# A change to a kernel

A Trainium2 kernel in Tile. Each change is traced through the code before it is run; then its result is given, and at the end why.

## The inputs

From the reference program:

~~~python
D_MODEL = 1024
BATCH = 1
SEQ = 1024
DEPTH = 1
CTX_LEN = 256
GRID_W = 64
D_CONV = 1024
CONV_W = 3
N_HEADS = 8
DK = 64
DV = 128
D_MLSTM = N_HEADS * DV
D_FF = 4 * D_MODEL
CHUNK = 128
N_DIR = 2
N_BRANCH = 2
EPS = 1e-6
STATE_SPLITS = (N_HEADS * DK, D_MLSTM, N_DIR * N_HEADS, N_DIR * N_HEADS)
REST_SPLITS = (N_HEADS * DK, D_MLSTM, D_CONV, D_CONV, D_CONV, N_BRANCH * D_MODEL)
COL_SPLITS = STATE_SPLITS + REST_SPLITS
D_IN = sum(COL_SPLITS)
N_STATE_COLS = sum(STATE_SPLITS)
COL_OFFSETS = tuple(np.cumsum(COL_SPLITS)[:-1].tolist())
STATE_OFFSETS = tuple(np.cumsum(STATE_SPLITS)[:-1].tolist())
F_GATE_OFFSET = N_HEADS * DK + D_MLSTM + N_DIR * N_HEADS
kernel_name = "hybrid_conv_mlstm_prefix_dit"
_drawn_inputs = setup_inputs
def setup_inputs(seed: int = 0) -> dict:
    key = jax.random.key(seed)
    ks = jax.random.split(key, 20)
    def nrm(k, shape, s):
        return jax.random.normal(k, shape, jnp.float32) * s
    b_in = nrm(ks[7], (DEPTH, D_IN), 0.02)
    b_in = b_in.at[:, F_GATE_OFFSET:F_GATE_OFFSET + N_DIR * N_HEADS].add(
        jnp.tile(jnp.linspace(3.0, 6.0, N_HEADS), N_DIR))
    return {
        "x": nrm(ks[0], (BATCH, SEQ, D_MODEL), 1.0),
        "c": nrm(ks[1], (BATCH, D_MODEL), 1.0),
        "ctx": nrm(ks[2], (BATCH, CTX_LEN, D_MODEL), 1.0),
        "c_ctx": nrm(ks[3], (D_MODEL,), 1.0),
        "w_mod": nrm(ks[4], (DEPTH, D_MODEL, 6 * D_MODEL), 0.5 * D_MODEL ** -0.5),
        "b_mod": nrm(ks[5], (DEPTH, 6 * D_MODEL), 0.02),
        "norm1_w": 1.0 + nrm(ks[6], (DEPTH, D_MODEL), 0.02),
        "w_in": nrm(ks[8], (DEPTH, D_MODEL, D_IN), D_MODEL ** -0.5),
        "b_in": b_in,
        "conv_w": nrm(ks[9], (DEPTH, CONV_W, D_CONV), 0.5),
        "mlstm_norm_w": 1.0 + nrm(ks[10], (DEPTH, D_MLSTM), 0.02),
        "w_conv_out": nrm(ks[11], (DEPTH, D_CONV, D_MODEL), D_CONV ** -0.5),
        "w_mlstm_out": nrm(ks[12], (DEPTH, D_MLSTM, D_MODEL), D_MLSTM ** -0.5),
        "w_out": nrm(ks[13], (DEPTH, D_MODEL, D_MODEL), D_MODEL ** -0.5),
        "norm2_w": 1.0 + nrm(ks[14], (DEPTH, D_MODEL), 0.02),
        "w_ff1": nrm(ks[15], (DEPTH, D_MODEL, D_FF), D_MODEL ** -0.5),
        "w_ff2": nrm(ks[16], (DEPTH, D_FF, D_MODEL), D_FF ** -0.5),
        "final_norm_w": 1.0 + nrm(ks[17], (D_MODEL,), 0.02),
    }
def setup_inputs(seed=0):
    import zlib
    import numpy as np
    out = dict(_drawn_inputs(seed))
    spreads = {}
    factors = {'ctx': 24.792,
     'c_ctx': 27.344,
     'norm1_w': 6.798,
     'mlstm_norm_w': 64.0,
     'norm2_w': 48.784,
     'final_norm_w': 8.045,
     'w_mlstm_out': 3.082}
    for name, (base, spread) in spreads.items():
        noise = np.random.default_rng([zlib.crc32(name.encode()), seed]).standard_normal(out[name].shape)
        drawn = base * np.exp(spread * noise) if base else spread * noise
        out[name] = __import__('jax').numpy.asarray(drawn.astype(out[name].dtype))
    for name, factor in factors.items():
        out[name] = (out[name] * factor).astype(out[name].dtype)
    return out
~~~

## The kernel

This version passes the check below. Parts that the changes do not touch are left out, as marked.

~~~python
from contextlib import ExitStack
import concourse.bass as bass
import concourse.tile as tile
from concourse import mybir
from concourse._compat import with_exitstack
F32 = mybir.dt.float32
F32R = mybir.dt.float32r
AF = mybir.ActivationFunctionType
ALU = mybir.AluOpType
PSUM = bass.MemoryType.PSUM
P = 128
D = 1024
KT = 8
T = 1024
TT = 8
NCTX = 2
H = 8
NF = 32
EPS = 1e-6
NPG = 37
NPG2 = 4
PUMP = 1300.0
F32N = (1, 2, 3, 4, 5, 8)
LO_G = (1, 4, 5, 6, 9, 11, 12, 15)
ORDER = (
    "x0 m0 x2 h0 m1 x3 o1 h3 o0 x1 n3 m2 m3 m4 h2 n2 o3 h1 r0 n1 o4 o2 y0 n0 r1 y1 c0 m6 f0 m5 m7 m9 o5 o6 f1 u0 r2 m8 y2 c1 "
    "f2 u1 o9 w0 o7 j1 c2 r3 o8 y3 u2 r4 m10 w1 z0 y4 c3 j0 m11 o11 f3 f4 j2 f5 f6 z1 c4 u3 g0 m12 m13 o10 m15 u4 g1 o13 r5 "
    "g2 y5 j4 m14 c5 o12 x7 o15 u5 r6 h7 o14 j3 r7 y6 c6 v0 y7 v1 x4 h4 u6 b0 j5 f7 x6 g3 c7 u7 n7 v2 x5 h6 j7 j6 g4 g5 h5 b1 "
    "g6 g7 x9 b2 x8 e0 n4 t1 n6 n5 f10 u10 f11 f12 t2 j10 u11 s1 f13 f14 t0 u14 u12 j12 s2 f15 h8 f16 u15 n8 g10 f17 j11 t3 "
    "u13 h9 j15 C0 s0 u17 n9 g11 u16 j13 g12 j14 f20 f21 g13 f22 f23 j17 s3 u20 j16 t5 g14 u21 g15 f24 s5 f25 f26 u25 u22 t4 "
# ... lines 31 to 37 stand in the diff
COLS = {}
_off = 0
for _name, _n in (("unit_b", NUNIT), ("n1", 8), ("n2", 8), ("mn", 8), ("cw", 24), ("bmod", 48), ("c2", 16)):
    COLS[_name] = (_off, _n)
    _off += _n
NCOL = _off
CST = {}
_off = 0
for _name, _n in (("ident", 128), ("mask", 256), ("ones", 128), ("ident2", 128), ("flip", 128), ("dsel", 128), ("t2", 64), ("tri", 256), ("e", 8), ("sel", 16), ("selt", 128), ("selc", 16), ("selct", 32), ("ec", 2), ("comb", 2)):
    if _name == "ident2":
        NCST0 = _off
    CST[_name] = (_off, _n)
    _off += _n
NCST = _off
@with_exitstack
def tile_block(ctx: ExitStack, tc: tile.TileContext, x, cx, w_mod1, w_mod, w_v0, w_v, w_unit, w_conv, w_mls, w_o, w_f1, w_f2, cols_d, rows_d, cst_d, out):
    nc = tc.nc
    pinned = [False]
    class Engine:
        def __init__(self, e):
            self.e = e
# ... lines 59 to 66 left out
    V, A, G, PE, SY = Engine(nc.vector), Engine(nc.scalar), Engine(nc.gpsimd), Engine(nc.tensor), nc.sync
    cpool = ctx.enter_context(tc.tile_pool(name="cpool", bufs=1))
    dpool = ctx.enter_context(tc.tile_pool(name="dpool", bufs=1, space=bass.MemoryType.DRAM))
    pg = ctx.enter_context(tc.tile_pool(name="pg", bufs=NPG))
    ws = ctx.enter_context(tc.tile_pool(name="ws", bufs=2))
    def dma(dst, src, pin=True):
        i = SY.dma_start(dst, src)
        if pin:
            tc.keep_in_program_order(i)
    uid = [0]
    def nm(s):
        uid[0] += 1
        return f"{s}_{uid[0]}"
    def page(shape, dt=F32, name="pg"):
        return pg.tile(shape, dt, tag="pg", name=nm(name))
    def half(name):
        return ws.tile([P, 512], F32, tag="half", name=nm(name), bufs=4)
# ... lines 84 to 94 left out
    ident, flip = C("ident"), C("flip")
    mask = C("mask").rearrange("p (d t) -> p d t", d=2)
    def split(src, hi, lo, eng_hi=None, eng_lo=None, pin=False):
        p, pinned[0] = pinned[0], pinned[0] or pin
        V.tensor_copy(hi, src) if eng_hi is V else A.activation(hi, src, AF.Copy)
        (eng_lo or G).tensor_tensor(lo, src, hi.bitcast(F32), op=ALU.subtract)
        pinned[0] = p
    def load_w_now(src, eng_lo=None, eng_hi=None):
        n = 1024
        st = ws.tile([P, n], F32, tag="wst", name=nm("wst"))
        dma(st, src, pin=False)
        hi = ws.tile([P, n], F32R, tag="whi", name=nm("whi"))
        lo = ws.tile([P, n], F32R, tag="wlo", name=nm("wlo"))
        split(st, hi, lo, eng_hi, eng_lo)
        return hi, lo
    stream, ready = [], []
    def fetch(n=1):
        while stream and len(ready) < n:
            ready.append(load_w_now(*stream.pop(0)))
    def take():
        fetch(1)
        w = ready.pop(0)
        fetch(1)
        return w
# ... lines 119 to 132 left out
    def keep(f):
        def call(*a, **kw):
            p, pinned[0] = pinned[0], True
            f(*a, **kw)
            pinned[0] = p
        return call
# ... lines 139 to 147 left out
    def bank(tag="g"):
        if tag == "g":
            pool = psg
            if psg2:
                pool = (psg, psg2[0])[turn[0] % 8 > 2]
                turn[0] += 1
            return pool.tile([P, 512], F32, tag="g", name=nm("psg"))
        return psm.tile([P, 512], F32, tag=tag, name=nm("ps" + tag), bufs=2 if tag == "o" else 1)
# ... lines 156 to 169 left out
    def wide(st, eng_hi=None, eng_lo=None):
        hi, lo = page([P, 1024], F32R, "whi"), page([P, 1024], F32R, "wlo")
        split(st, hi, lo, eng_hi, eng_lo, pin=True)
        return hi, lo
    def load_wide(src, **kw):
        st = page([P, 1024], name="wst")
        dma(st, src)
        return wide(st, **kw)
    def load_wide_s(src, **kw):
        st = ws.tile([P, 1024], F32, tag="wst", name=nm("wst"))
        dma(st, src)
        return wide(st, **kw)
    dma(cst0, cst_d[:, :NCST0])
    def rstd_of(xt, scratch):
        ss = ws.tile([P, 1], F32, tag="ss", name=nm("ss"))
        keep(A.activation)(scratch, xt, AF.Square, accum_out=ss)
        sd = ws.tile([P, 1], F32, tag="sd", name=nm("sd"))
        A.activation(sd, ss, AF.Sqrt, bias=eps_c, scale=1.0 / D)
        rs = ws.tile([P, 1], F32, tag="rs", name=nm("rs"))
        V.reciprocal(rs, sd)
        return rs
    def transposed(tiles, k):
        b = bank(("m0", "o", "m1", "o")[k % 4])
        for j, t in enumerate(tiles):
            PE.transpose(b[:, j * P : (j + 1) * P], xs[t][:, k * P : (k + 1) * P], ident)
        return b[:, : len(tiles) * P]
    comb = ws.tile([4, 2], F32, tag="comb", name="comb", bufs=1)
    dma(comb, cst_d[0:4, CST["comb"][0] : CST["comb"][0] + 2])
    mcol = bank("u")
# ... lines 199 to 201 left out
    def mod_load(n):
        w = page([P, 1024], name="wmod")
        dma(w, w_mod1[n // 2, n % 2])
        if n in F32N:
            return [(sil4, w)]
        hi, lo = [page([P, 1024], F32R, t_) if n % 2 else ws.tile([P, 1024], F32R, tag=t_, name=nm(t_)) for t_ in ("whi", "wlo")]
        A.activation(hi, w, AF.Copy)
        lows["o", n] = lambda: (G if n in LO_G else V).tensor_tensor(lo, w, hi.bitcast(F32), op=ALU.subtract)
        return [(silr, hi), (silr, lo)]
    def mod_rows(k):
        b = bank("o")[0:4, 0:256]
        for n in (2 * k, 2 * k + 1):
            ops = loads.pop(n)
            for j in range(4):
                for i, (a, w_) in enumerate(ops):
                    PE.matmul(b, a[:, 4 * (n % 2) + j, :], w_[:, j * 256 : j * 256 + 256], start=n % 2 == 0 and j == 0 and i == 0, stop=n % 2 == 1 and j == 3 and i == len(ops) - 1)
        return b
    def mod_cols(k, r):
        for s_ in range(2):
            PE.matmul(mcol[:, 4 * k + 2 * s_ : 4 * k + 2 * s_ + 2], r[:, s_ * P : (s_ + 1) * P], comb, start=True, stop=True)
        V.tensor_tensor(mod1[:, :, :, k], mcol[:, 4 * k : 4 * k + 4].rearrange("p (s v) -> p v s", s=2), bmod1[:, :, k][:, None, :].to_broadcast([P, 2, 2]), op=ALU.add)
        V.tensor_scalar(mod1[:, :, 1, k], mod1[:, :, 1, k], 1.0, col("n1", k), op0=ALU.add, op1=ALU.mult)
    hh_ = [page([P, T], F32R, "hh") for _ in range(KT)]
    hl_ = [page([P, T], F32R, "hl") for _ in range(KT)]
    def modulate(src, hi, sh, sc, i, keep=None):
        tmp = keep if keep is not None else half("mtmp")[:, : src.free_size()]
        if i % 2 and keep is None:
            A.activation(tmp, src, AF.Identity, bias=sh, scale=sc)
        else:
            V.tensor_scalar(tmp, src, sc, sh, op0=ALU.mult, op1=ALU.add)
        if hi is not None:
            A.activation(hi, tmp, AF.Copy)
        return tmp
    def modulate_split(src, hi, lo, sh, sc, i, keep=None):
        tmp = modulate(src, hi, sh, sc, i, keep)
        if hi is not None:
            (G if i % 2 else V).tensor_tensor(lo, tmp, hi.bitcast(F32), op=ALU.subtract)
    def cs_(k):
        return slice((k % 4) * 256, (k % 4) * 256 + 256)
    PASS = ((0, 0), (0, 1), (1, 0))
    def gemm_unit(w, act, rate=1.0):
        o = [bank(), bank()]
        for hf in range(2):
            for k in range(KT):
                for i, (a, b) in enumerate(PASS):
                    PE.matmul(o[hf], w[a][:, k * P : (k + 1) * P], act[b][k][:, hf * 512 : hf * 512 + 512], start=k == 0 and i == 0, stop=k == KT - 1 and i == 2)
                pump(650 * rate)
        return o
    hT = (hh_, hl_)
    def gemm_k(w, act, hf, o, k):
        for i, (a, b) in enumerate(PASS):
            for w_, o_ in zip(w, o):
                PE.matmul(o_, w_[a][:, k * P : (k + 1) * P], act[b][k][:, hf * 512 : hf * 512 + 512], start=k == 0 and i == 0, stop=k == KT - 1 and i == 2)
    def gemm_half(w, act, hf, o):
        for k in range(KT):
            gemm_k(w, act, hf, o, k)
    kb8 = cpool.tile([P, 4], F32, name="kb8")
    V.tensor_scalar(kb8, col("unit_b", U_K, 4), 0.125, None, op0=ALU.mult)
    def evac_k(p, kT, o, hf):
        A.activation(kT[:, hf * 512 : hf * 512 + 512], o, AF.Identity, bias=kb8[:, p : p + 1], scale=0.125)
    def evac_q(p, q2, o, hf):
        for hh in range(2):
            for dd in range(2):
                A.activation(
                    q2[hf][dd * 64 : dd * 64 + 64, hh, :], o[hh * 64 : hh * 64 + 64, :],
                    AF.Identity, bias=col("unit_b", U_Q + p)[hh * 64 : hh * 64 + 64, :],
                )
    for p in range(1, 4):
        stream += [(w_v[p - 1, :, 0:1024],), (w_v[p - 1, :, 1024:2048], V), (w_unit[U_K + p],), (w_unit[U_Q + p],)]
    stream += [(w_unit[U_O + h],) for h in range(H)]
    for n in range(KT):
        stream += [(w_unit[U_MB + n],), (w_mls[n],)]
    for j in range(KT):
        stream += [(w_unit[U_X + j],), (w_unit[U_GC + j],), (w_unit[U_GB + j],)]
    for n in range(KT):
# ... lines 277 to 283 stand in the diff
    def v_out(p):
        vb = wm.tile([P, 256], F32, tag="vb", name=nm("vb"), bufs=1)
        dma(vb, rows_d[0:1, p * 256 : p * 256 + 256].to_broadcast([P, 256]), pin=p == 0)
        va = [page([P, 2, 4, 129], name="va") for _ in range(2)]
        vc = wm.tile([P, 2, 2, 129], F32, tag="vc", name=nm("vc"), bufs=1)
        for t_ in (*va, vc):
            G.memset(t_[:, :, :, 128:129], 1.0)
        return va, vc, vb
    def load_v0(i):
        kn = min(3, KT - 3 * i)
        st = ws.tile([P, 1024], F32, tag="wst", name=nm("v0s"))[:, :864].rearrange("p (k n) -> p k n", n=288)
        dma(st[:, :kn, :], w_v0[:, 3 * i : 3 * i + kn, :])
        hi, lo = [ws.tile([P, 3, 288], F32R, tag=t_, name=nm(t_)) if i < 2 else page([P, 3, 288], F32R, t_) for t_ in ("whi", "wlo")]
        A.activation(hi[:, :kn, :], st[:, :kn, :], AF.Copy)
        lows["b", i] = lambda: V.tensor_tensor(lo[:, :kn, :], st[:, :kn, :], hi[:, :kn, :].bitcast(F32), op=ALU.subtract)
        return [(hi[:, k, :], lo[:, k, :]) for k in range(kn)]
    def begin_v(p):
        wts = []
        fetch(2)
        for _ in range(2):
            hi, lo = [w.rearrange("p (k n) -> p k n", n=256) for w in ready.pop(0)]
            wts += [(hi[:, k, :], lo[:, k, :]) for k in range(4)]
            fetch(1)
        return *v_out(p), wts, 256
    def chunk_v(p, c, vs):
        _, _, _, wts, n = vs
        o = bank()
        for k in range(KT):
# ... lines 312 to 316 left out
            for i, (a, b) in enumerate(((0, 0), (0, 1), (1, 0))):
                PE.matmul(o[:, :n], acts[a], wts[k][b], start=k == 0 and i == 0, stop=k == KT - 1 and i == 2)
# ... lines 319 to 321 left out
    def chunk_out(p, c, vs, o):
        va, vc, vb, _, _ = vs
        dst = va[c // 4][:, :, c % 4, 0:128] if c < 8 else vc[:, :, c - 8, 0:128]
        V.tensor_tensor(dst, o[:, 0:256].rearrange("p (h v) -> p h v", h=2), vb.rearrange("p (h v) -> p h v", h=2), op=ALU.add)
        if p == 0:
            for i in range(2):
                gd_ = (gz[:, i, 0:128].rearrange("p (d c h) -> p d c h", d=2, c=8)[:, :, c] if c < 8 else gz[:, i, 128:160].rearrange("p (d c h) -> p d c h", d=2, c=2)[:, :, c - 8])
                s_ = slice(i * 16, i * 16 + 16)
                V.tensor_tensor(gd_, o[:, 256 + i * 16 : 272 + i * 16].rearrange("p (d h) -> p d h", d=2), gb[:, s_].rearrange("p (d h) -> p d h", d=2), op=ALU.add)
    def proj_v(p):
        vs = begin_v(p)
        for c in (8, 9, 0, 1, 2, 3, 4, 5, 6, 7):
            chunk_out(p, c, vs, chunk_v(p, c, vs))
            if c == 5:
                fetch(1)
        return vs[:2]
    def proj_k(p):
        w = take() if p else wkq[0]
        kT = page([P, T], name="kT") if p else kT0
        if p:
            o = gemm_unit(w, hT)
            for hf in range(2):
                evac_k(p, kT, o[hf], hf)
        kcT = half("kcT")[:, 0:256]
        o = bank()
        for k in range(KT):
            for i, (a, b) in enumerate(PASS):
                PE.matmul(o[:, :256], w[a][:, k * P : (k + 1) * P], (hch, hcl)[b][k // 4][:, cs_(k)], start=k == 0 and i == 0, stop=k == KT - 1 and i == 2)
        pump(2600)
        A.activation(kcT, o[:, :256], AF.Identity, bias=kb8[:, p : p + 1], scale=0.125)
        return kT, kcT
    def proj_q(p):
        q2 = [page([P, 2, 512], name="q2") for _ in range(2)]
        o = gemm_unit(take(), hT)
        for hf in range(2):
            evac_q(p, q2, o[hf], hf)
        return q2
    gt = {n_: cpool.tile([P, 160 if n_ == "a" else 128], F32, name="gt_" + n_) for n_ in ("a", "wk", "gd")}
    ga = gt["a"]
    gv = {n_: t_[:, 0:128].rearrange("p (d c h) -> p d c h", d=2, c=8) for n_, t_ in gt.items()}
# ... lines 362 to 364 left out
    nmd = dpool.tile([2, P, P], F32, name="nmd")
    nmv = nmd.rearrange("i (d c h) t -> i d c h t", d=2, c=8)
    def gates():
# ... lines 368 to 379 left out
        A.activation(u, u, AF.Exp, scale=-1.0)
        V.tensor_scalar(v, u, 1.0, None, op0=ALU.add)
        V.tensor_scalar(r, v, -1.0, None, op0=ALU.add)
        V.tensor_tensor(r, u, r, op=ALU.subtract)
        V.reciprocal(rc, v)
        V.tensor_tensor(r, r, rc, op=ALU.mult)
        A.activation(v, v, AF.Ln)
        V.tensor_tensor(r, r, v, op=ALU.add)
        V.scalar_tensor_tensor(lf, f, 0.0, r, op0=ALU.min, op1=ALU.subtract)
# ... lines 389 to 417 left out
        at = small(128)
        for d in range(2):
            rows = slice(d * 64, d * 64 + 64)
# ... lines 421 to 441 left out
        V.tensor_reduce(mpr, sel, axis=mybir.AxisListType.X, op=ALU.add)
# ... lines 443 to 445 left out
        V.tensor_scalar(dg2, ident, ne, None, op0=ALU.mult)
        A.activation(dec, mpr, AF.Exp, bias=ne)
# ... lines 448 to 454 left out
        ts, td, nmr = small(128), small(64), small(256).rearrange("p (i t) -> p i t", i=2)
# ... lines 456 to 475 left out
    for t_ in wqz:
        G.memset(t_, 0.0)
    def mlstm(p, va, vc, kT, kcT, q2):
# ... lines 479 to 500 left out
        us = [page([P, 2, 4, 129], name="us") for _ in range(2)]
# ... lines 502 to 574 left out
        A.activation(ssq, ssq, AF.Sqrt, bias=eps_c, scale=1.0 / 128)
# ... lines 576 to 595 left out
    def feat(g, k):
        v, sl = (0, slice(g * 512, g * 512 + 512)) if g < 2 else (1, cs_(k))
        hi, lo = (hh_[k], hl_[k]) if g < 2 else (hch[k // 4], hcl[k // 4])
# ... lines 599 to 602 left out
    def square(t):
        xh = page([P, D], name="xh")
        ss = ws.tile([P, 1], F32, tag="ss", name=nm("ss"))
        A.activation(xh, xs[t], AF.Square, accum_out=ss)
        sd = ws.tile([P, 1], F32, tag="sd", name=nm("sd"))
        A.activation(sd, ss, AF.Sqrt, bias=eps_c, scale=1.0 / D)
        made["h", t] = xh, sd
    def hat(t):
        xh, sd = made.pop(("h", t))
        rs = ws.tile([P, 1], F32, tag="rs", name=nm("rs"))
        V.reciprocal(rs, sd)
        V.tensor_scalar(xh, xs[t], rs, None, op0=ALU.mult)
        xs[t] = xh
    def item(i):
# ... lines 617 to 620 left out
        elif op in "obz":
# ... lines 622 to 641 left out
        elif op == "u":
            hi, _, sh, sc = feat(g, k)
            made[op, n] = modulate(made.pop(("f", n)), hi, sh, sc, k)
        elif op == "j":
            hi, lo, _, _ = feat(g, k)
            (G if k % 2 else V).tensor_tensor(lo, made.pop(("u", n)), hi.bitcast(F32), op=ALU.subtract)
        elif op == "w":
            st = ws.tile([P, 1024], F32, tag="wst", name=nm("wst"))
            dma(st, w_unit[(U_K, U_Q)[n]])
            hi, lo = page([P, 1024], F32R, "whi"), page([P, 1024], F32R, "wlo")
# ... lines 652 to 658 left out
        elif op == "e":
            evac_k(0, kT0, accs[n][0], n)
            evac_q(0, q20, accs[n][1], n)
        elif op == "v":
            wv0.extend(load_v0(n))
        elif op == "t":
            made[op, n] = chunk_v(0, n, vs0)
        elif op == "s":
            chunk_out(0, n, vs0, made.pop(("t", n)))
        elif op == "C":
            dma(cst1, cst_d[:, NCST0:])
    pinned[0] = True
    for i in ORDER.split():
        item(i)
    pinned[0] = False
    pumps.append(gates())
    kT, kcT = proj_k(0)
    pumps.append(mlstm(0, *vs0[:2], kT, kcT, q20))
    for p in range(1, 4):
# ... lines 678 to 680 left out
        pumps.append(mlstm(p, va, vc, kT, kcT, q2))
    def evac2(o, f):
        for hf in range(2):
            f(o[hf], slice(hf * 512, hf * 512 + 512))
    Bh, Bl = [], []
    def o_unit(h):
        o = gemm_unit(take(), hT)
        while hsT[h] is None:
            pump_one()
        hi, lo = page([P, T], F32R, "Bh"), page([P, T], F32R, "Bl")
        def f(b, s):
            sg = half("sg")
            A.activation(sg, b, AF.Sigmoid, bias=col("unit_b", U_O + h))
            V.tensor_tensor(sg, sg, hsT[h][:, s], op=ALU.mult)
            split(sg, hi[:, s], lo[:, s], eng_lo=V)
        evac2(o, f)
        Bh.append(hi)
        Bl.append(lo)
# ... lines 699 to 703 left out
    psg2.append(ctx.enter_context(tc.tile_pool(name="psg2", bufs=5, space=PSUM)))
    pg2 = ctx.enter_context(tc.tile_pool(name="pg2", bufs=NPG2))
    def page2(shape, dt=F32, name="pg2"):
        return pg2.tile(shape, dt, tag="pg2", name=nm(name))
    def gated(mu, act, n, f, rate=0.0):
        om = gemm_unit(take(), hT, rate)
        sg = [half("sg") for _ in range(2)]
        for hf in range(2):
            A.activation(sg[hf], om[hf], AF.Sigmoid, bias=col("unit_b", mu + n))
        oy = gemm_unit(take(), act, rate)
        for hf in range(2):
            f(oy[hf], sg[hf], slice(hf * 512, hf * 512 + 512))
    m2 = cpool.tile([P, 4, 8], F32, name="m2")
    ones_r = pg2.tile([P, P], F32R, tag="ones", name="ones_r", bufs=1)
    V.tensor_copy(ones_r, C("ones"))
    def mod_rest():
        for s in range(4):
            acc = page([P, D], name="macc")
            for k in range(KT):
                st = pg2.tile([P, D], F32, tag="mst", name=nm("mst"), bufs=1)
                dma(st, w_mod[k * P : (k + 1) * P, s * D : (s + 1) * D], pin=False)
                if k == 0:
                    V.tensor_scalar(acc, st, sil[:, k, 0:1], None, op0=ALU.mult)
                else:
                    V.scalar_tensor_tensor(acc, st, sil[:, k, 0:1], acc, op0=ALU.mult, op1=ALU.add)
                yield
            hl2 = [page([P, 2, 512], F32R, "mhl") for _ in range(2)]
            for hf in range(2):
                split(acc[:, hf * 512 : hf * 512 + 512], hl2[hf][:, 0], hl2[hf][:, 1], eng_lo=V)
            yield
            yield
            for hf in range(2):
                b = bank()
                for i in range(2):
                    PE.matmul(b, ones_r, hl2[hf][:, i], start=i == 0, stop=i == 1)
                pr = half("mpr").rearrange("p (k j) -> p k j", k=4)
                V.tensor_tensor(pr, b.rearrange("p (k j) -> p k j", k=4), ident[:, None, :].to_broadcast([P, 4, P]), op=ALU.mult)
# ... lines 741 to 750 stand in the diff
        return g
    pumps.append(mod_rest())
    t2 = []
    for n in range(KT):
        t = page2([P, T], name="t2") if n < NPG2 else page([P, T], name="t2")
        gated(U_MB, B, n, lambda b, sg, s: V.tensor_tensor(t[:, s], b, sg, op=ALU.mult), MOD_RATE)
        t2.append(t)
    Ah, Al, Af = [], [], []
    def split_a():
        hi, lo = page([P, T], F32R, "Ah"), page([P, T], F32R, "Al")
        split(Af.pop(0), hi, lo)
        Ah.append(hi)
        Al.append(lo)
    for j in range(KT):
        o = gemm_unit(take(), hT, MOD_RATE)
        xin = page([P, T], name="xin")
        evac2(o, lambda b, s: A.activation(xin[:, s], b, AF.Identity, bias=col("unit_b", U_X + j)))
        o = gemm_unit(take(), hT, MOD_RATE)
        evac2(o, lambda b, s: V.scalar_tensor_tensor(xin[:, s], b, col("unit_b", U_GC + j), xin[:, s], op0=ALU.add, op1=ALU.mult))
        a = page([P, T], name="cva")
        V.tensor_scalar(a, xin, col("cw", 8 + j), None, op0=ALU.mult)
        av = a.rearrange("p (r t) -> p r t", t=64)
        uv = xin.rearrange("p (r t) -> p r t", t=64)
        V.scalar_tensor_tensor(av[:, :, 1:64], uv[:, :, 0:63], col("cw", j), av[:, :, 1:64], op0=ALU.mult, op1=ALU.add)
        V.scalar_tensor_tensor(av[:, :, 0:63], uv[:, :, 1:64], col("cw", 16 + j), av[:, :, 0:63], op0=ALU.mult, op1=ALU.add)
        o = gemm_unit(take(), hT, MOD_RATE)
        evac2(o, lambda b, s: V.scalar_tensor_tensor(a[:, s], b, col("unit_b", U_GB + j), a[:, s], op0=ALU.add, op1=ALU.mult))
        Af.append(a)
        if j < 4:
            split_a()
    while Af:
        split_a()
    drain()
    for n in range(KT):
        def f(b, sg, s):
            V.tensor_tensor(sg, b, sg, op=ALU.mult)
            G.tensor_tensor(t2[n][:, s], t2[n][:, s], sg, op=ALU.add)
        gated(U_MA, (Ah, Al), n, f)
    Mh, Ml = [], []
    for n in range(KT):
        hi, lo = page([P, T], F32R, "Mh"), page([P, T], F32R, "Ml")
        split(t2[n], hi, lo, eng_lo=V if n % 2 else G)
        Mh.append(hi)
# ... lines 794 to 803 stand in the diff
        for q in range(4):
            w = take()
            for kk in range(2):
                k = 2 * q + kk
                for j, b in enumerate(bs):
                    t = 4 * tg + j
                    for i, (a_, w_) in enumerate(PASS):
                        PE.matmul(b, (Mh, Ml)[a_][k][:, t * P : (t + 1) * P], w[w_][:, kk * 512 : kk * 512 + 512], start=k == 0 and i == 0, stop=k == KT - 1 and i == 2)
        for j, b in enumerate(bs):
            t = 4 * tg + j
            tmp = half("otmp")
            keep(V.tensor_tensor)(tmp, b, g1[:, s_], op=ALU.mult)
            (G if j % 2 else V).tensor_tensor(x1[t][:, s_], x1[t][:, s_], tmp, op=ALU.add)
    def norm2(tg):
        hats = []
        for t in range(4 * tg, 4 * tg + 4):
            xh = page([P, D], name="xh")
# ... lines 821 to 837 stand in the diff
            dma(x1[t], x[t * P : (t + 1) * P, :])
    load_x1(0)
    out_proj(0, 0)
    load_x1(1)
# ... lines 842 to 932 stand in the diff
        yc = 0 if t < TT - 1 else YC
# ... lines 934 to 940 stand in the diff
        k, n = w.shape
        return np.ascontiguousarray(w.reshape(KT, P, n // P, P).transpose(2, 1, 0, 3).reshape(n // P, P, KT * P))
    def colv(v):
        return v.reshape(-1, P).T
    w_in, b_in = i["w_in"][0], i["b_in"][0]
    o = {}
    o["x"] = i["x"][0]
    o["cx"] = i["ctx"][0]
    wm_ = i["w_mod"][0]
    o["w_mod1"] = wm_[:, : 2 * D].reshape(2, 4, P, 2, KT, P).transpose(4, 0, 2, 1, 3, 5).reshape(KT, 2, P, 1024)
    o["w_mod"] = wm_[:, 2 * D :]
    wv = w_in[:, 512:1536]
    v0 = np.concatenate([wv[:, 0:256], w_in[:, 1536:1568]], axis=1)
    o["w_v0"] = v0.reshape(KT, P, 288).transpose(1, 0, 2)
    o["w_v"] = wv[:, 256:].reshape(KT, P, 3, 256).transpose(2, 1, 0, 3).reshape(3, P, KT * 256)
    reg = [(0, 512), (1568, 512), (2080, 1024), (3104, 1024), (4128, 1024), (5152, 1024), (6176, 2048)]
    o["w_unit"] = units(np.concatenate([w_in[:, s : s + n] for s, n in reg], axis=1))
    o["w_conv"] = units(i["w_conv_out"][0])
    o["w_mls"] = units(i["w_mlstm_out"][0])
    o["w_o"] = i["w_out"][0].reshape(4, 2, P, 2, 512).transpose(3, 0, 2, 1, 4).reshape(2, 4, P, 1024)
    o["w_f1"] = units(i["w_ff1"][0])
    o["w_f2"] = i["w_ff2"][0]
    bm = i["b_mod"][0].reshape(6, D)
# ... lines 964 to 971 left out
    o["rows"] = np.concatenate([b_in[512:1568], i["final_norm_w"]])[None, :]
    r = np.arange(P)
    eye = np.eye(P)
    d_, c_, h_ = r // 64, (r // 8) % 8, r % 8
# ... lines 976 to 981 left out
    sel = (d_ * 8 + h_)[:, None] == dh[None, :]
# ... lines 983 to 986 left out
    cst = {
        "ident": eye, "ident2": eye, "flip": eye[::-1], "dsel": (d_[:, None] == d_[None, :]) * 1.0,
# ... lines 989 to 991 left out
        "sel": sel * 1.0, "selt": rows128(sel.T * 1.0), "selc": rows128(selc * 1.0), "selct": rows128(selc.T * 1.0),
# ... lines 993 to 998 left out
def kernel(**inputs):
# ... lines 1000 to 1006 left out
    for name, a in _layout({k: _np.asarray(v) for k, v in inputs.items()}).items():
        arrays[f"in_{name}_dram"] = a
        args.append(nc.dram_tensor(f"in_{name}_dram", a.shape, _mybir.dt.from_np(a.dtype), kind="ExternalInput").ap())
    args.append(nc.dram_tensor("out_0_dram", (T, D), F32, kind="ExternalOutput").ap())
# ... lines 1011 to 1013 left out
    return r.results[0]["out_0_dram"].reshape(1, T, D)
~~~

## The check

Each version is built for the chip and then run in the instruction-level simulator with its race detector on. The run must end, and the outputs must be finite and agree with the reference within bounds. A version can fail by a data race, a semaphore race, a deadlock, NaN or inf, wrong values, a read of memory that it has not written, or a refusal by the build. The simulator fills memory that was never written with NaN and refuses most reads of bytes that still belong to an earlier tile. Tile gives a tile its slot at its first write; tiles of one tag take their slots in the order in which the code first writes them, while other ready work may be reordered; a deadlock over slots is found when the kernel is built. The race detector takes semaphore waits and drains, with what follows from them, as order. Queue order serves between TensorE's matmuls and transposes, except in the row-tile case below; on another engine it does not order a compute instruction's write after an earlier compute instruction's read, whatever the distance. It also counts as data races, when nothing orders them, two engines on one PSUM bank and 32-partition quadrant, reads included; two matmuls from different row tiles of one tiling mode into one bank and quadrant; and two Pool instructions in which different Q7 cores both read or both write the same 16 partitions, the cores being counted from each operand's start partition. A wait on an engine's compute instruction covers its earlier compute instructions. Most reads of SBUF or PSUM bytes last written under another tensor's name are refused, padding included.

## Change 1, to the kernel above

~~~diff
--- before.py
+++ after.py
@@ -31,7 +31,6 @@
     "f27 j25 g16 u26 j22 s4 j21 g17 j26 u24 u27 t6 e1 j27 s6 t7 j20 u23 j23 s7 j24 t8 s8 t9 s9 "
 )
 MOD_RATE = 0.16
-CUTS = (0, 384, 704, 1024)
 YC = 448
 U_K, U_Q, U_O, U_X, U_GC, U_GB, U_MA, U_MB = 0, 4, 8, 16, 24, 32, 40, 48
 NUNIT = 56
@@ -277,7 +276,6 @@
         stream += [(w_unit[U_MA + n],), (w_conv[n],)]
     for _ in range(2):
         stream += [(w_o[hf, q], V if q % 2 else G) for hf in range(2) for q in range(4)]
-    stream += [(w_f1[f],) for f in range(2, NF)]
     gb = wm.tile([P, 32], F32, name="gb", bufs=1)
     dma(gb, rows_d[0:1, 1024:1056].to_broadcast([P, 32]))
     gz = wm.tile([P, 2, 160], F32, tag="e", name="gz", bufs=3)
@@ -741,10 +739,10 @@
                 V.tensor_reduce(m2[:, s, 4 * hf : 4 * hf + 4], pr, axis=mybir.AxisListType.X, op=ALU.add)
             V.tensor_tensor(m2[:, s], m2[:, s], col("bmod", 16 + 8 * s, 8), op=ALU.add)
         V.scalar_tensor_tensor(m2[:, 2], m2[:, 2], 1.0, col("n2", 0, 8), op0=ALU.add, op1=ALU.mult)
-    def grow(s):
+    def grow(s, bs=None):
         g = page([P, D], name="grow")
         for hf in range(2):
-            b = bank()
+            b = bs[hf] if bs else bank()
             for k in range(4):
                 PE.transpose(b[:, k * P : (k + 1) * P], m2[:, s, 4 * hf + k : 4 * hf + k + 1].to_broadcast([P, P]), ident)
             A.copy(g[:, hf * 512 : hf * 512 + 512], b)
@@ -794,10 +792,17 @@
         Ml.append(lo)
     g1 = grow(0)
     x1 = [None] * TT
-    h2f = [page([P, 2, 512], name="h2f") for _ in range(4)]
-    h2h = [page([P, T], F32R, "h2h") for _ in range(KT)]
-    h2l = [page([P, T], F32R, "h2l") for _ in range(KT)]
-    h2 = (h2h, h2l)
+    x1s = dpool.tile([TT, P, D], F32, name="x1s")
+    f0 = [page([P, 2, 512], name="f0") for _ in range(4)]
+    f1 = []
+    ops = {}
+    def feat2(fs, k):
+        return fs[k // 2][:, k % 2, :]
+    def operand(i):
+        ops[i] = [(page([P, 2, 512], F32R, "oh"), page([P, 2, 512], F32R, "ol")) for _ in range(2)]
+    def part(i, k):
+        hi, lo = ops[i][k // 2]
+        return hi[:, k % 2, :], lo[:, k % 2, :]
     def out_proj(tg, hf):
         s_ = slice(hf * 512, hf * 512 + 512)
         bs = [bank() for _ in range(4)]
@@ -821,17 +826,16 @@
             rs = rstd_of(x1[t], xh)
             V.tensor_scalar(xh, x1[t], rs, None, op0=ALU.mult)
             hats.append(xh)
+            dma(x1s[t], x1[t], pin=False)
         return hats
-    def h2_features(tg, hats):
-        sl = slice(tg * 512, tg * 512 + 512)
-        for k in range(KT):
-            b = bank()
-            for j, xh in enumerate(hats):
-                PE.transpose(b[:, j * P : (j + 1) * P], xh[:, k * P : (k + 1) * P], ident)
-            if tg == 0:
-                modulate_split(b, None, None, m2[:, 1, k : k + 1], m2[:, 2, k : k + 1], k, keep=h2f[k // 2][:, k % 2, :])
-            else:
-                modulate_split(b, h2h[k][:, sl], h2l[k][:, sl], m2[:, 1, k : k + 1], m2[:, 2, k : k + 1], k)
+    def h2_feature(hats, fs, k, b):
+        for j, xh in enumerate(hats):
+            PE.transpose(b[:, j * P : (j + 1) * P], xh[:, k * P : (k + 1) * P], ident)
+        sh, sc = m2[:, 1, k : k + 1], m2[:, 2, k : k + 1]
+        if k >= 4:
+            A.activation(feat2(fs, k), b, AF.Identity, bias=sh, scale=sc)
+        else:
+            V.tensor_scalar(feat2(fs, k), b, sc, sh, op0=ALU.mult, op1=ALU.add)
     def load_x1(tg):
         for t in range(4 * tg, 4 * tg + 4):
             x1[t] = page2([P, D], name="x1") if t < NPG2 else page([P, D], name="x1")
@@ -842,91 +846,301 @@
     out_proj(0, 1)
     hats = norm2(0)
     out_proj(1, 0)
-    h2_features(0, hats)
-    w1_0 = [load_wide(w_f1[f], eng_lo=V) for f in range(2)]
+    for k in range(KT):
+        h2_feature(hats, f0, k, bank())
+    NP = NF // 2
+    fq = [dpool.tile([NP, P, n], F32, name=f"fq{i}") for i, n in enumerate((512, 1024, 1024, 1024))]
+    raw, aw = {}, {}
+    def load_pair(p):
+        raw[p] = []
+        for n in (p, p + NP):
+            st = ws.tile([P, 1024], F32, tag="wst", name=nm("wst"))
+            dma(st, w_f1[n], pin=False)
+            raw[p].append(st)
+    L, R = slice(0, 512), slice(512, 1024)
+    def first_row(p, own=False):
+        hi, lo = [page([P, 1024], F32R, t_) if own else ws.tile([P, 1024], F32R, tag=t_, name=nm(t_)) for t_ in ("whi", "wlo")]
+        split(raw[p][0], hi, lo, eng_lo=V)
+        aw[p, "a"] = hi, lo
+    def sums(p):
+        a, c = raw[p]
+        s12, s34 = page([P, 1024], name="s12"), page([P, 1024], name="s34")
+        V.tensor_tensor(s12[:, L], c[:, L], c[:, R], op=ALU.add)
+        V.tensor_tensor(s12[:, R], s12[:, L], a[:, L], op=ALU.subtract)
+        V.tensor_tensor(s34[:, L], a[:, L], c[:, L], op=ALU.subtract)
+        V.tensor_tensor(s34[:, R], a[:, R], s12[:, R], op=ALU.subtract)
+        aw[p, "f"] = s12, s34
+    def second_row(p):
+        s12, s34 = aw.pop((p, "f"))
+        c = raw.pop(p)[1]
+        for n_, s_ in (("s12", s12), ("s34", s34)):
+            hi, lo = page2([P, 1024], F32R, "sh"), page2([P, 1024], F32R, "sl")
+            split(s_, hi, lo, eng_lo=V)
+            aw[p, n_] = hi, lo
+        t = page([P, 2, 512], F32R, "a22")
+        split(c[:, R], t[:, 0], t[:, 1], eng_lo=V)
+        aw[p, "d"] = t[:, 0], t[:, 1]
+    FACTOR = {1: ("a", 0, "B11"), 2: ("a", 4, "B21"), 3: ("s34", 4, "B22"), 4: ("d", 0, "T4"), 5: ("s12", 0, "T1"), 6: ("s12", 4, "T2"), 7: ("s34", 0, "T3")}
+    def product(p, m, o, more=False, last=True):
+        n_, k0, b_ = FACTOR[m]
+        w = aw[p, n_]
+        for k in range(4):
+            act = part(b_, k)
+            for i, (a, b) in enumerate(PASS):
+                keep(PE.matmul)(o, w[a][:, (k0 + k) * P : (k0 + k + 1) * P], act[b], start=not more and k == 0 and i == 0, stop=last and k == 3 and i == 2, skip_group_check=True)
+    w_ahead = 3
+    load_pair(0)
+    first_row(0)
+    load_pair(1)
+    first_row(1)
     out_proj(1, 1)
+    for i in ("B11", "B21"):
+        operand(i)
     for k in range(KT):
-        split(h2f[k // 2][:, k % 2, :], h2h[k][:, 0:512], h2l[k][:, 0:512], eng_hi=V if k % 2 else A, eng_lo=G if k % 2 else V)
+        h_, l_ = part("B11" if k < 4 else "B21", k % 4)
+        split(feat2(f0, k), h_, l_, eng_hi=V if k % 2 else A, eng_lo=V)
     hats = norm2(1)
-    g2 = grow(3)
-    NB = 4
-    fw = None
-    def load_fw():
-        w = page([P, D], name="fw")
-        dma(w, rows_d[0:1, 1056:2080].to_broadcast([P, D]))
-        return w
-    fetch(2)
-    for blk in range(NF // NB):
-        fh = [page([P, T], F32R, "fh") for _ in range(NB)]
-        fl = [page([P, T], F32R, "fl") for _ in range(NB)]
-        w2 = []
-        def relu2(f, b, hf):
-            s = slice(hf * 512, hf * 512 + 512)
-            r = half("relu")
-            A.activation(r, b, AF.Relu)
-            A.activation(r, r, AF.Square)
-            split(r, fh[f][:, s], fl[f][:, s], eng_hi=V, eng_lo=V)
-        def load_w2(f):
-            w2.append(load_wide_s(w_f2[(blk * NB + f) * P : (blk * NB + f + 1) * P, :]))
-        for f in range(NB):
-            if blk == 0 and f == 0:
-                for hf in range(2):
-                    if hf:
-                        h2_features(1, hats)
-                    o = [bank(), bank()]
-                    gemm_half(w1_0, h2, hf, o)
-                    for i in range(2):
-                        relu2(i, o[i], hf)
-            elif blk or f > 1:
-                o = gemm_unit(take(), h2)
-                for hf in range(2):
-                    relu2(f, o[hf], hf)
-            load_w2(f)
-        last = blk == NF // NB - 1
-        for tp in range(1 if last else TT // 2):
-            o = [[bank(), bank()] for _ in range(2)]
-            for fs in (range(NB - 1), range(NB - 1, NB)):
-                for j in range(2):
-                    t = 2 * tp + j
-                    for f in fs:
-                        for i, (a_, w_) in enumerate(PASS):
-                            for hf in range(2):
-                                PE.matmul(o[j][hf], (fh, fl)[a_][f][:, t * P : (t + 1) * P], w2[f][w_][:, hf * 512 : hf * 512 + 512], start=f == 0 and i == 0, stop=f == NB - 1 and i == 2)
-            for j in range(2):
-                t = 2 * tp + j
-                for hf in range(2):
-                    s = slice(hf * 512, hf * 512 + 512)
+    fb = [bank() for _ in range(8)]
+    fturn = [0]
+    def fbank():
+        fturn[0] += 1
+        return fb[(fturn[0] - 1) % 8]
+    us, xb, fc = {}, {}, {}
+    def ubuf(name):
+        return ws.tile([P, 512], F32, tag=name, name=nm(name), bufs=2)
+    def m1(p):
+        xb[p] = fbank()
+        product(p, 1, xb[p])
+        us[p] = half("u2")
+        A.copy(us[p], xb[p])
+    def m2_(p):
+        product(p, 2, xb[p], more=True)
+        fc[p] = page([P, 1024], name="fc"), page([P, 1024], name="fd")
+        A.activation(fc[p][0][:, L], xb.pop(p), AF.Relu)
+    def rest(p, ahead=()):
+        y = fbank()
+        product(p, 6, y)
+        u2 = us.pop(p)
+        V.tensor_tensor(u2, y, u2, op=ALU.add)
+        if p in xb:
+            m2_(p)
+        c, d = fc.pop(p)
+        w_ = fbank()
+        product(p, 7, w_, last=True)
+        z = fbank()
+        product(p, 5, z)
+        u4 = half("u4")
+        V.tensor_tensor(u4, z, u2, op=ALU.add)
+        V.tensor_tensor(d[:, R], w_, u4, op=ALU.add)
+        v = fbank()
+        product(p, 3, v)
+        V.tensor_tensor(c[:, R], v, u4, op=ALU.add)
+        A.activation(c[:, R], c[:, R], AF.Relu)
+        A.activation(c, c, AF.Square)
+        dma(fq[0][p], c[:, L], pin=False)
+        product(p, 4, w_, more=True)
+        V.tensor_tensor(d[:, L], w_, u2, op=ALU.add)
+        A.activation(d, d, AF.Relu)
+        A.activation(d, d, AF.Square)
+        dma(fq[1][p], d, pin=False)
+        g_, h_ = page([P, 1024], name="f12"), page([P, 1024], name="f34")
+        V.tensor_tensor(g_[:, L], c[:, R], d[:, R], op=ALU.add)
+        V.tensor_tensor(g_[:, R], g_[:, L], c[:, L], op=ALU.subtract)
+        V.tensor_tensor(h_[:, L], c[:, L], c[:, R], op=ALU.subtract)
+        V.tensor_tensor(h_[:, R], d[:, L], g_[:, R], op=ALU.subtract)
+        dma(fq[2][p], g_, pin=False)
+        dma(fq[3][p], h_, pin=False)
+    EARLY = 2
+    for p in range(EARLY):
+        m1(p)
+    f1 += [page([P, 2, 512], name="f1") for _ in range(4)]
+    for k in range(KT):
+        h2_feature(hats, f1, k, fb[EARLY + k % (8 - EARLY)])
+    fturn[0] = EARLY
+    for p in range(EARLY):
+        m2_(p)
+    sums(0)
+    second_row(0)
+    t2f = [page([P, 2, 512], name="t2f") for _ in range(2)]
+    for k in range(4):
+        V.tensor_tensor(feat2(f0, k), feat2(f1, k), feat2(f0, k), op=ALU.subtract)
+        V.tensor_tensor(feat2(t2f, k), feat2(f1, 4 + k), feat2(f0, k), op=ALU.subtract)
+        if k == 0:
+            operand("T2")
+        split(feat2(t2f, k), *part("T2", k), eng_lo=V)
+    operand("T3")
+    for k in range(4):
+        V.tensor_tensor(feat2(f1, k), feat2(f1, 4 + k), feat2(f1, k), op=ALU.subtract)
+        split(feat2(f1, k), *part("T3", k), eng_lo=V)
+    for i, src in (("T1", lambda k: feat2(f0, k)), ("B22", lambda k: feat2(f1, 4 + k)), ("T4", lambda k: feat2(f0, 4 + k))):
+        operand(i)
+        for k in range(4):
+            if i == "T4":
+                V.tensor_tensor(src(k), src(k), feat2(t2f, k), op=ALU.subtract)
+            split(src(k), *part(i, k), eng_lo=V)
+    for p in range(NP):
+        if p + 1 < NP:
+            if p + 1 >= EARLY:
+                first_row(p + 1)
+            sums(p + 1)
+            if p + 2 < NP:
+                load_pair(p + 2)
+        if p >= EARLY:
+            m1(p)
+        rest(p)
+        if p + 1 < NP:
+            second_row(p + 1)
+    g2 = grow(3, fb[0:2])
+    U = [ws.tile([P, 512], F32, tag="fU", name=nm("fU"), bufs=1) for _ in range(0)]
+    X, Y = fb[0:4], fb[4:8]
+    SRC = {1: (0, 0), 2: (1, 0), 4: (1, 1), 5: (2, 0), 6: (2, 1), 7: (3, 0), 3: (3, 1)}
+    wq = {}
+    def quarter(q, k, dst=None):
+        if dst is None:
+            if k % 2 == 0:
+                wq[q, k // 2] = page([P, 2, 512], name="wq")
+            dst = wq[q, k // 2][:, k % 2, :]
+        r = (k + NP * (q // 2)) * P
+        dma(dst, w_f2[r : r + P, (q % 2) * 512 : (q % 2) * 512 + 512], pin=False)
+    def wblock(q, k):
+        return wq[q, k // 2][:, k % 2, :]
+    fring = {}
+    def ring(n_, i, dt):
+        j = i % 4
+        if (n_, j) not in fring or True:
+            fring[n_, j] = ws.tile([P, 1024], dt, tag=n_, name=nm(n_)) if j < 2 else page([P, 1024], dt, n_)
+        return fring[n_, j]
+    steps = [(m, k) for m in (1, 5, 2, 6, 7, 3, 4) for k in range(NP)]
+    made2 = {}
+    def prepare(i):
+        m, k = steps[i]
+        st = ring("wst", i, F32)
+        t_, h_ = SRC[m]
+        dma(st[:, L], fq[t_][k][:, h_ * 512 : h_ * 512 + 512], pin=False)
+        b = st[:, R]
+        if m == 1:
+            quarter(0, k)
+            b = wblock(0, k)
+        elif m == 5:
+            quarter(1, k)
+            V.tensor_tensor(wblock(0, k), wblock(1, k), wblock(0, k), op=ALU.subtract)
+            b = wblock(0, k)
+        elif m == 2:
+            quarter(2, k, b)
+        elif m == 6:
+            quarter(3, k)
+            V.tensor_tensor(wblock(0, k), wblock(3, k), wblock(0, k), op=ALU.subtract)
+            b = wblock(0, k)
+        elif m == 7:
+            V.tensor_tensor(b, wblock(3, k), wblock(1, k), op=ALU.subtract)
+        elif m == 3:
+            b = wblock(3, k)
+        else:
+            quarter(2, k, b)
+            V.tensor_tensor(b, b, wblock(0, k), op=ALU.subtract)
+        hi, lo = ring("whi", i, F32R), ring("wlo", i, F32R)
+        if m in (2, 7, 4):
+            split(st, hi, lo, eng_lo=V)
+        else:
+            split(st[:, L], hi[:, L], lo[:, L], eng_lo=V)
+            split(b, hi[:, R], lo[:, R], eng_lo=V)
+        made2[i] = hi, lo
+    def step(i, ts, o, more, last):
+        m, k = steps[i]
+        ab = made2[i]
+        for j in ts:
+            for n_, (a, b) in enumerate(PASS):
+                keep(PE.matmul)(o[j], ab[a][:, j * P : (j + 1) * P], ab[b][:, R], start=not more and k == 0 and n_ == 0, stop=last and k == NP - 1 and n_ == 2, skip_group_check=True)
+    def four(name):
+        t = [page2([P, 2, 512], name=name) for _ in range(2)]
+        return [t[j // 2][:, j % 2, :] for j in range(4)]
+    def residual(o, u, t, hf):
+        s = slice(hf * 512, hf * 512 + 512)
+        if u is not None:
+            V.tensor_tensor(u, o, u, op=ALU.add)
+            o = u
+        tmp = half("ftmp")
+        V.tensor_tensor(tmp, o, g2[:, s], op=ALU.mult)
+        V.tensor_tensor(x1[t][:, s], x1[t][:, s], tmp, op=ALU.add)
+    def load_rows(ts):
+        for t in ts:
+            x1[t] = page([P, D], name="x1")
+            dma(x1[t], x1s[t], pin=False)
+    fw = [None]
+    AHEAD = 3
+    LAST = 4
+    tail = len(steps) - LAST
+    for i in range(AHEAD):
+        prepare(i)
+    for i in range(tail):
+        m, k = steps[i]
+        if i + AHEAD < len(steps):
+            prepare(i + AHEAD)
+        step(i, range(4), Y if m in (5, 6, 3) else X, m in (2, 4), True)
+        if m == 2 and k == 0:
+            load_rows(range(4))
+        if m == 7 and k == 0:
+            load_rows(range(4, 8))
+            fw[0] = page([P, D], name="fw")
+            dma(fw[0], rows_d[0:1, 1056:2080].to_broadcast([P, D]))
+        if k == NP - 1:
+            if m == 1:
+                ua, ub = four("ua"), four("ub")
+                for j in range(4):
+                    A.copy(ua[j], X[j])
+            elif m == 5:
+                for j in range(4):
+                    V.tensor_tensor(ub[j], Y[j], ua[j], op=ALU.add)
+            elif m == 2:
+                for j in range(4):
+                    residual(X[j], None, j, 0)
+            elif m == 6:
+                for j in range(4):
+                    V.tensor_tensor(ua[j], Y[j], ua[j], op=ALU.add)
+                    V.tensor_tensor(ub[j], Y[j], ub[j], op=ALU.add)
+            elif m == 7:
+                for j in range(4):
                     tmp = half("ftmp")
-                    V.tensor_tensor(tmp, o[j][hf], g2[:, s], op=ALU.mult)
-                    (V if last else G).tensor_tensor(x1[t][:, s], x1[t][:, s], tmp, op=ALU.add)
-                if last:
+                    V.tensor_tensor(tmp, X[j], ub[j], op=ALU.add)
+                    V.tensor_tensor(tmp, tmp, g2[:, R], op=ALU.mult)
+                    V.tensor_tensor(x1[4 + j][:, R], x1[4 + j][:, R], tmp, op=ALU.add)
+                    tmp = half("ftmp")
+                    V.tensor_tensor(tmp, ua[j], g2[:, L], op=ALU.mult)
+                    V.tensor_tensor(x1[4 + j][:, L], x1[4 + j][:, L], tmp, op=ALU.add)
+            else:
+                for j in range(4):
+                    residual(Y[j], ub[j], j, 1)
+                for t in range(4):
                     y = page([P, D], name="y")
                     rs = rstd_of(x1[t], y)
-                    if fw is None:
-                        fw = load_fw()
-                    V.scalar_tensor_tensor(y, x1[t], rs, fw, op0=ALU.mult, op1=ALU.mult)
+                    V.scalar_tensor_tensor(y, x1[t], rs, fw[0], op0=ALU.mult, op1=ALU.mult)
                     dma(out[t * P : (t + 1) * P, :], y, pin=False)
-    for t in range(2, TT):
-        cuts = CUTS if t == TT - 1 else (0, 512, 1024)
-        y = page([P, D], name="y")
-        xf = page([P, D], name="xf")
+    for i in range(tail + AHEAD, len(steps)):
+        prepare(i)
+    for j in range(4):
+        t = 4 + j
+        cuts = (0, 512) if j < 3 else (0, 288, 512)
+        n = len(cuts)
+        y, xf = page([P, D], name="y"), page([P, D], name="xf")
         ss = ws.tile([P, 4], F32, tag="ss4", name=nm("ss4"))
-        n = len(cuts) - 1
-        rows = slice(t * P, (t + 1) * P)
-        for c in range(n):
-            s = slice(cuts[c], cuts[c + 1])
-            w = cuts[c + 1] - cuts[c]
-            o = bank()[:, :w]
-            for f in range(NB):
-                for i, (a_, w_) in enumerate(PASS):
-                    PE.matmul(o, (fh, fl)[a_][f][:, rows], w2[f][w_][:, s], start=f == 0 and i == 0, stop=f == NB - 1 and i == 2)
+        A.activation(y[:, R], x1[t][:, R], AF.Square, accum_out=ss[:, 0:1])
+        V.tensor_scalar(ss[:, 0:1], ss[:, 0:1], 1.0 / D, EPS, op0=ALU.mult, op1=ALU.add)
+        G.tensor_tensor(xf[:, R], x1[t][:, R], fw[0][:, R], op=ALU.mult)
+        for c in range(1, n):
+            s = slice(cuts[c - 1], cuts[c])
+            w = cuts[c] - cuts[c - 1]
+            for i in range(tail, len(steps)):
+                m, k = steps[i]
+                ab = made2[i]
+                for n_, (a, b) in enumerate(PASS):
+                    keep(PE.matmul)(X[j][:, s], ab[a][:, j * P : (j + 1) * P], ab[b][:, 512 + cuts[c - 1] : 512 + cuts[c]], start=False, stop=i == len(steps) - 1 and n_ == 2, skip_group_check=True)
             tmp = half("ftmp")[:, :w]
-            V.tensor_tensor(tmp, o, g2[:, s], op=ALU.mult)
+            V.tensor_tensor(tmp, X[j][:, s], g2[:, s], op=ALU.mult)
             V.tensor_tensor(x1[t][:, s], x1[t][:, s], tmp, op=ALU.add)
             A.activation(y[:, s], x1[t][:, s], AF.Square, accum_out=ss[:, c : c + 1])
             if c + 1 < n:
-                V.tensor_scalar(ss[:, c : c + 1], ss[:, c : c + 1], 1.0 / D, EPS if c == 0 else ss[:, c - 1 : c], op0=ALU.mult, op1=ALU.add)
-            (V if c + 1 == n else G).tensor_tensor(xf[:, s], x1[t][:, s], fw[:, s], op=ALU.mult)
+                V.tensor_scalar(ss[:, c : c + 1], ss[:, c : c + 1], 1.0 / D, ss[:, c - 1 : c], op0=ALU.mult, op1=ALU.add)
+            (V if c + 1 == n else G).tensor_tensor(xf[:, s], x1[t][:, s], fw[0][:, s], op=ALU.mult)
         rs = ws.tile([P, 2], F32, tag="rs2", name=nm("rs2"))
         A.activation(rs[:, 0:1], ss[:, n - 1 : n], AF.Sqrt, bias=ss[:, n - 2 : n - 1], scale=1.0 / D)
         V.reciprocal(rs[:, 1:2], rs[:, 0:1])
@@ -934,7 +1148,7 @@
         if yc:
             A.activation(y[:, :yc], xf[:, :yc], AF.Copy, scale=rs[:, 1:2])
         V.tensor_scalar(y[:, yc:], xf[:, yc:], rs[:, 1:2], None, op0=ALU.mult)
-        dma(out[rows, :], y, pin=False)
+        dma(out[t * P : (t + 1) * P, :], y, pin=False)
 def _layout(i):
     import numpy as np
     def units(w):
~~~

### Trace

1. Hunks in order.
   - `CUTS` goes.
   - The `w_f1` entries leave `stream`.
   - `grow` may take given banks.
   - `h2f/h2h/h2l` are replaced by a DRAM tile `x1s`, pages `f0` and operand pages `oh/ol` (tag `pg`).
   - `norm2` gains a store of `x1` to `x1s`; `h2_features` becomes `h2_feature` per k.
   - The feed-forward is rewritten as two seven-product (Winograd) block multiplications. It uses `load_pair` (tag `wst`), `first_row` (tags `whi`, `wlo`), `sums` and `second_row` (tags `pg` and `pg2`), eight banks `fb`, DRAM tiles `fq`, and a tail over column cuts.

2. First multiplication, algebra. `sums` gives s12 L = A21+A22, s12 R = that − A11, s34 L = A11−A21 and s34 R = A12−S2. T1 = f1−f0 on k<4, T2 = f1(4+k)−T1, T3 = f1(4+k)−f1(k). `V.tensor_tensor(src(k), src(k), feat2(t2f, k), op=ALU.subtract)` makes B21−T2, which is −T4, so adding M4 in `product(p, 4, w_, more=True)` has the right sign. In `rest`, u2 = M6+M1, u4 = M5+u2, d R = M7+u4, c R = M3+u4, and d L = M7−M4+u2. All four blocks come out right. The in-place change of `f0` follows the B11 and B21 splits in code, so those operands keep the old values.

3. Second multiplication. `SRC` maps M1 to fq0, M2 and M4 to the halves of fq1, M5 and M6 to fq2, M7 and M3 to fq3. Block 0 of `wq` goes B11, T1, T2; m=4 uses B21−T2. X holds M1 then M1+M2, is evacuated, restarts at m=7, and then collects −M4, the last four k steps of it in the tail. `ua` is added for columns L of rows 4..7 at m=7. The result is right block by block.

4. PSUM. Eight consecutive `bank()` calls with `turn[0] % 8 > 2` give three tiles from `psg` and five from `psg2`, whatever the phase. `m1(0)` and `m1(1)` first write fb[0] and fb[1], the features fb[2..7]. `rest(0)` uses 2,3,4,5 and `rest(1)` 6,7,0,1; xb[0] and xb[1] were popped by `m2_` before that. Each continuing group stays in its own bank with `start=False`, so no other `first_mm` clears its bits; the Trainium skill's PSUM page places that clearing over the bank and the written quadrants.

5. Is the number of `w_o` units already loaded when `load_pair` runs known? `stream` now ends in 16 `w_o` units, and four `out_proj` calls take four each. `take` does `fetch(1)`, pops, then `fetch(1)`, so it leaves one unit in `ready`. The old count also closes: 30 `w_f1` units were consumed as 2 in block 0 and 4 in each of 7 more blocks. So after `out_proj(1, 0)` exactly unit #0 of `out_proj(1, 1)` is loaded, and #1, #2, #3 are loaded inside `out_proj(1, 1)`.

6. Tag `wst` in code order around that point. `load_w_now` writes `st = ws.tile([P, n], F32, tag="wst", ...)`; `load_pair` writes `ws.tile([P, 1024], F32, tag="wst", ...)`. Neither gives `bufs`, so the tag has two slots. The order of first writes is: #0, a0, c0 (`load_pair(0)`), a1, c1 (`load_pair(1)`), then #1, #2, #3 from `out_proj(1, 1)`. Slots go in that order, so #1 cannot get one before a1 and c1 have theirs.

7. When are a0 and c0 released? `first_row(0)` reads a0, but `sums(0)` reads both (`a, c = raw[p]`), and `second_row(0)` reads c0 again (`c = raw.pop(p)[1]`). In code `sums(0)` stands after `out_proj(1, 1)`, `norm2(1)`, `m1`, the `f1` features and `m2_`. Until `sums(0)` has run, both slots stay held by a0 and c0; a1 cannot be loaded, and nor can #1.

8. Could the scheduler run `sums(0)` early, as it needs only a0 and c0? Its first writes go into `s12` and `s34`, which are `page` tiles of tag `pg`. Earlier in code the same tag is first written by the four `xh` of `norm2(1)`, then by the `f1` pages and `fc`. Tiles of one tag are first written in code order, so `s12` waits for `xh` of t=4. That `xh` is written by `keep(A.activation)(scratch, xt, AF.Square, ...)` with xt = x1[4], which must contain the `hf=1` addition of `out_proj(1, 1)`.

9. That addition reads `tmp`, made from bank `b`, complete only after q = 0..3. q=0 uses #0 and can run. q=1 needs #1, hence the slot of step 6.
   The ring closes: #1's `wst` slot waits for a1 and c1, which wait for a0 and c0 to be released. That waits for `sums(0)`, whose page waits for `xh` of `norm2(1)`. That waits for `out_proj(1, 1)` q=1, which waits for #1. No engine or queue choice breaks it.

10. Does the version before have the same ring? There, `load_wide` puts its stage in a `page`, not in `wst`, and both `w1_0` loads are split at once, so nothing holds a `wst` slot across `out_proj(1, 1)`. The ring is new with `load_pair(1)` placed ahead of that call. The assigned `w_ahead = 3` is read by no printed line, so it does not alter the fetching.

11. `whi` and `wlo` also tighten. First rows 0 and 1 fill both slots once #0 is used, and #1 then needs `m1(0)` and `m2_(0)` to finish. `m2_(0)` in turn writes `fc`, a `pg` page that also comes after `xh` of `norm2(1)`. This is a second ring of the same form, independent of `wst`.

12. Remaining places, briefly. `G.tensor_tensor(xf[:, R], ...)` reads only SBUF and is legal on Pool. DMAs touch SBUF and DRAM only. `U` is an empty list. `load_rows` reads `x1s` under the name that `norm2` stored. `ss` columns in the tail are written before use: column 0 by the R half, later ones by `accum_out`. No unwritten read turns up.

13. Weighing. The arithmetic and banks hold, but two slot cycles exist on every schedule that respects first-write order within a tag. They are met while slots are assigned, before any instruction is simulated. The forecast is that the build finds a deadlock over slots at `out_proj(1, 1)`.

Verdict before the run: it deadlocks (chance of passing: 4 in 100).

### Result

The version deadlocked.

~~~text
DeadlockException: Deadlock detected!
Tile wst_1540_9341 (needed by I-9342, InstDMACopy from kernel.py::72) is waiting for a slot of tag 'wst' of pool 'ws' (bufs=2); all of that tag's slots are held by wst_1536_9333, wst_1537_9335.
If the tiles on a line above must be live at the same time, raise bufs= for their tag or give some of them another tag.
  line 1225, in kernel: with _tile.TileContext(nc) as tc:
~~~

## Trying a fix

Steps 6 to 9 found this ring: wst_1536 and wst_1537 are a0 and c0, and wst_1540 is a1. Both early pairs need storage outside tag `wst`. Step 11's ring asks the same of their `whi` and `wlo`, so pages through `own` serve both.

~~~diff
--- before.py
+++ after.py
@@ -852,8 +852,8 @@
     fq = [dpool.tile([NP, P, n], F32, name=f"fq{i}") for i, n in enumerate((512, 1024, 1024, 1024))]
     raw, aw = {}, {}
-    def load_pair(p):
+    def load_pair(p, own=False):
         raw[p] = []
         for n in (p, p + NP):
-            st = ws.tile([P, 1024], F32, tag="wst", name=nm("wst"))
+            st = page([P, 1024], name="wst") if own else ws.tile([P, 1024], F32, tag="wst", name=nm("wst"))
             dma(st, w_f1[n], pin=False)
             raw[p].append(st)
@@ -890,8 +890,8 @@
                 keep(PE.matmul)(o, w[a][:, (k0 + k) * P : (k0 + k + 1) * P], act[b], start=not more and k == 0 and i == 0, stop=last and k == 3 and i == 2, skip_group_check=True)
     w_ahead = 3
-    load_pair(0)
-    first_row(0)
-    load_pair(1)
-    first_row(1)
+    load_pair(0, own=True)
+    first_row(0, own=True)
+    load_pair(1, own=True)
+    first_row(1, own=True)
     out_proj(1, 1)
     for i in ("B11", "B21"):
~~~

The `w_o` units keep `wst`, `whi` and `wlo` to themselves, so both rings open. Pages are the risk: before `out_proj(1, 1)` 29 live plus eight new make 37, equal to `NPG`, and `hats` can still leave. Operand T4 again reaches 37, while `rest(0)` stays within it. Every count fits in code order, but an uncounted page or a value or race fault hidden so far could still fail it. Chance of passing: 77 in 100.

The patched version passed the check.

The pass confirms that both rings are gone and that the page counts fit; no run tested the `whi`/`wlo` half alone, and the patched version was not run on a chip. The patch cures the fault for the check, adds no wait and keeps the early loads. It gives up eight `pg` pages for a while: four stages, including the second rows c0 and c1, and four operands. No other printed place needs mending.

## Why change 1 failed

The rule comes from the check's description: a tile gets its slot at its first write, and tiles of one tag are first written in code order. `wst` has two slots. Before the change, `load_wide` staged both early `w_f1` units in pages and split them at once, so `out_proj(1, 1)` had the tag to itself.

A second, shorter ring goes through a1 as well: `s12` is a page first written after `fc[1]`, and `fc[1]` needs `product(1, 2)`, hence a1. So moving the four early calls behind `out_proj(1, 1)` would not have been enough.

On a chip. The build stops while the instructions are being ordered, so no program exists and nothing reaches a chip.

The trace in hindsight. Steps 6 to 9 decided it.

Step 11 is false in its link: "`m2_(0)` in turn writes `fc`, a `pg` page that also comes after `xh`". The last reader of that `whi` is `product(0, 2)`, which does not wait for `fc`. One tie is `A.copy(us[p], xb[p])`: it must read the bank before `product(0, 2)` adds to it, and `us[0]` is a `half` tile behind the `otmp` tiles of `out_proj(1, 1)`. That second ring was not run by itself; the patched version lacks it, since its first rows 0 and 1 use pages.

Step 8 lists `fc` but misses the shorter ring through `fc[1]` and a1. Step 10 ties the ring to `load_pair(1)`, which is too narrow: with `load_pair(0)` alone ahead of `out_proj(1, 1)`, a0 and c0 already hold both slots until `sums(0)`, and #1 waits for them. Step 13 places the deadlock at `out_proj(1, 1)`; the tile that the message names as waiting is a1, from `load_pair(1)` just before that call.

To carry over. When loads into a small rotating tag are hoisted ahead of a phase that streams through the same tag, find each staged tile's last reader and check whether that reader waits, through its data, through the slot of its own output or through an earlier instruction that it must follow, on work that needs a later tile of the small tag.
